# A change to a kernel

A Trainium2 kernel in raw Bass. Each change is traced through the code before it is run; then its result is given, and at the end why.

## The inputs

From the reference program:

~~~python
D_MODEL = 1024
BATCH = 1
SEQ = 1024
DEPTH = 2
N_MIXERS = 2
N_MLA = (DEPTH + 1) // 2
N_LRU = DEPTH // 2
MLA_HEADS = 8
QK_NOPE_DIM = 128
QK_ROPE_DIM = 64
V_HEAD_DIM = 128
Q_LORA_RANK = 384
KV_LORA_RANK = 256
ROPE_THETA = 10000.0
Q_BLOCK = 128
ATTN_SCALE = 1.0 / math.sqrt(QK_NOPE_DIM + QK_ROPE_DIM)
LRU_WIDTH = D_MODEL
LRU_BLOCKS = 8
LRU_BLOCK_SIZE = LRU_WIDTH // LRU_BLOCKS
CONV_WIDTH = 4
LRU_C = 8.0
FFN_HIDDEN = 4 * D_MODEL
NORM_EPS = 1e-6
kernel_name = "hybrid_mla_rglru_sandwich_trunk"
_drawn_inputs = setup_inputs
def setup_inputs(seed: int = 0) -> dict:
    key = jax.random.key(seed)
    ks = jax.random.split(key, 24)
    f32 = jnp.float32
    def nrm(k, shape, fan_in):
        return jax.random.normal(k, shape, f32) * (fan_in ** -0.5)
    def gain(k, shape):
        return 1.0 + 0.05 * jax.random.normal(k, shape, f32)
    x = jax.random.normal(ks[0], (BATCH, SEQ, D_MODEL), f32)
    positions = jnp.broadcast_to(jnp.arange(SEQ, dtype=jnp.int32), (BATCH, SEQ))
    mla_in = Q_LORA_RANK + KV_LORA_RANK + QK_ROPE_DIM
    u = jax.random.uniform(ks[14], (N_LRU, LRU_WIDTH), f32, 0.9, 0.999)
    s0 = u ** (1.0 / LRU_C)
    lam = jnp.log(s0) - jnp.log1p(-s0)
    return {
        "x": x,
        "positions": positions,
        "mix_pre_norm": gain(ks[1], (DEPTH, D_MODEL)),
        "mix_post_norm": gain(ks[2], (DEPTH, D_MODEL)),
        "ffn_pre_norm": gain(ks[3], (DEPTH, D_MODEL)),
        "ffn_post_norm": gain(ks[4], (DEPTH, D_MODEL)),
        "mla_w_in": nrm(ks[5], (N_MLA, D_MODEL, mla_in), D_MODEL),
        "mla_q_norm": gain(ks[6], (N_MLA, Q_LORA_RANK)),
        "mla_kv_norm": gain(ks[7], (N_MLA, KV_LORA_RANK)),
        "mla_w_uq": nrm(ks[8], (N_MLA, Q_LORA_RANK, MLA_HEADS * (QK_NOPE_DIM + QK_ROPE_DIM)), Q_LORA_RANK),
        "mla_w_ukv": nrm(ks[9], (N_MLA, KV_LORA_RANK, MLA_HEADS * (QK_NOPE_DIM + V_HEAD_DIM)), KV_LORA_RANK),
        "mla_w_o": nrm(ks[10], (N_MLA, MLA_HEADS * V_HEAD_DIM, D_MODEL), MLA_HEADS * V_HEAD_DIM),
        "lru_w_in": nrm(ks[11], (N_LRU, D_MODEL, 2 * LRU_WIDTH), D_MODEL),
        "lru_conv_w": nrm(ks[12], (N_LRU, CONV_WIDTH, LRU_WIDTH), CONV_WIDTH),
        "lru_conv_b": 0.01 * jax.random.normal(ks[13], (N_LRU, LRU_WIDTH), f32),
        "lru_w_a": nrm(ks[15], (N_LRU, LRU_BLOCKS, LRU_BLOCK_SIZE, LRU_BLOCK_SIZE), LRU_BLOCK_SIZE),
        "lru_b_a": 0.01 * jax.random.normal(ks[16], (N_LRU, LRU_WIDTH), f32),
        "lru_w_x": nrm(ks[17], (N_LRU, LRU_BLOCKS, LRU_BLOCK_SIZE, LRU_BLOCK_SIZE), LRU_BLOCK_SIZE),
        "lru_b_x": 0.01 * jax.random.normal(ks[18], (N_LRU, LRU_WIDTH), f32),
        "lru_lambda": lam,
        "lru_w_out": nrm(ks[19], (N_LRU, LRU_WIDTH, D_MODEL), LRU_WIDTH),
        "ffn_w_up": nrm(ks[20], (DEPTH, D_MODEL, FFN_HIDDEN), D_MODEL),
        "ffn_w_down": nrm(ks[21], (DEPTH, FFN_HIDDEN, D_MODEL), FFN_HIDDEN),
    }
def setup_inputs(seed=0):
    import zlib
    import numpy as np
    out = dict(_drawn_inputs(seed))
    spreads = {}
    factors = {'lru_conv_b': 4.212, 'lru_b_a': 63.146, 'lru_b_x': 24.706}
    for name, (base, spread) in spreads.items():
        noise = np.random.default_rng([zlib.crc32(name.encode()), seed]).standard_normal(out[name].shape)
        drawn = base * np.exp(spread * noise) if base else spread * noise
        out[name] = __import__('jax').numpy.asarray(drawn.astype(out[name].dtype))
    for name, factor in factors.items():
        out[name] = (out[name] * factor).astype(out[name].dtype)
    return out
~~~

## The kernel

This version passes the check below. Parts that the changes do not touch are left out, as marked.

~~~python
from collections import namedtuple
from contextlib import ExitStack
import numpy as np
import concourse.bass as bass
from concourse import mybir
F32 = mybir.dt.float32
F32R = mybir.dt.float32r
BF16 = mybir.dt.bfloat16
I32 = mybir.dt.int32
ACT = mybir.ActivationFunctionType
ALU = mybir.AluOpType
AX = mybir.AxisListType
P = 128
D = 1024
SEQ = 1024
TB = SEQ // P
KT = D // P
HALF = 512
NORM_EPS = 1e-6
HEADS = 8
# ... lines 21 to 26 left out
GH = 4
GROUPS = HEADS // GH
# ... lines 29 to 35 left out
CH = D // P
# ... lines 37 to 39 left out
KB = 1024
AT_HT = 7 * KB
AT_S = AT_HT + 64 * KB
AT_RAW = AT_S + 32 * KB
AT_W = AT_RAW + 16 * KB
def inverse_frequencies():
    return (ROPE_THETA ** (-np.arange(0, ROPE, 2) / ROPE)).astype(np.float32)
def trunk(nc, x, positions, inv_freq, gains, qkv_gain, w_in_q, w_in_kv, w_heads, w_rope, w_o,
          w_rec, w_gate, w_ax, lru_vec, w_out, w_up, w_down, out):
    base = (nc.sbuf_base + 31) // 32 * 32
    def at(name, shape, dtype, offset):
        return nc.alloc_sbuf_tensor_at(name, [P, *shape], dtype, offset=base + offset)
    with ExitStack() as ctx:
# ... lines 53 to 55 left out
        ps = ctx.enter_context(nc.psum_tensor("ps", [P, 8, HALF], F32))
        psf = ps[:].rearrange("p b n -> p (b n)")
# ... lines 58 to 69 left out
        hth = at("hth", [KT, SEQ], F32R, AT_HT)
        htl = at("htl", [KT, SEQ], F32R, AT_HT + 32 * KB)
        raw = at("raw", [4, D], F32, AT_RAW)
        rows = at("rows", [TB, D], F32, AT_S)
# ... lines 74 to 76 left out
        def f32(ap):
            return ap.bitcast(F32)
# ... lines 79 to 82 left out
        E = sems("end", "x_in0", "x_in1", "gain_in", "y_ready", "ss_y", "var_y", "rstd_y", "scaled", "x_new", "ss_x", "var_x",
                 "rstd_x", "hn", "turned", "ht_hi", "ht_lo", "x_out0", "x_out1")
        X_IN = sems("input", *(f"block{tb}" for tb in range(TB)))
        def pre(n, k):
            return TB * n + k
# ... lines 88 to 95 left out
        def x_block(n, tb):
            return rows[:, tb, :] if n == 0 else xt[:, tb % 2, :]
# ... lines 98 to 101 left out
        def end_loads(sp, n):
            if n == 0:
                sp.dma_start(rows[:, 0, :], x_src[0][0]).then_inc(x_loaded(0, 0)[0], 16)
                sp.dma_start(gain0[:], gains[0:1, :].partition_broadcast(P)).then_inc(E.gain_in, 16)
                for tb in range(1, TB):
                    if tb <= 3:
                        mla_in_loads(sp, [tb - 1])
                    sp.dma_start(rows[:, tb, :], x_src[0][tb]).then_inc(x_loaded(0, tb)[0], 16)
# ... lines 110 to 113 left out
            sp.dma_start(raw[:, GAIN, :], gains[2 * n - 1:2 * n, :].partition_broadcast(P)).then_inc(E.gain_in, 16)
            if n < 4:
                sp.dma_start(raw[:, GAIN + 1, :], gains[2 * n:2 * n + 1, :].partition_broadcast(P)).then_inc(E.gain_in, 16)
# ... lines 117 to 119 left out
        def end_sync(sp, n):
            for tb in range(TB):
                sp.wait_ge(E.x_new, post(n, tb + 1))
                sp.dma_start(x_dst[n][tb], xt[:, tb % 2, :]).then_inc(x_stored(n, tb)[0], 16)
                if tb + 2 < TB:
                    sp.wait_ge(*x_stored(n, tb))
                    if n < 4:
                        sp.wait_ge(E.hn, pre(n, tb + 1))
                    sp.dma_start(xt[:, tb % 2, :], x_src[n][tb + 2]).then_inc(x_loaded(n, tb + 2)[0], 16)
            sp.wait_ge(*x_stored(n, TB - 2))
# ... lines 130 to 144 stand in the diff
                act.activation(junk[:], rows[:, step, :], ACT.Square,
                               accum_out=stat[:, 0, n, step:step + 1]).then_inc(E.ss_y, 1)
            tb = step - 1
            if 0 <= tb < TB and n < 4:
# ... lines 149 to 154 left out
                act.wait_ge(E.ss_x, pre(n, tb))
                if n > 0:
# ... lines 157 to 167 stand in the diff
                pool.wait_ge(E.ss_y, post(n, step + 1))
                pool.tensor_scalar(stat[:, 1, n, col], stat[:, 0, n, col], 1.0 / D, NORM_EPS, ALU.mult, ALU.add).then_inc(E.var_y, 1)
# ... lines 170 to 172 left out
            if 0 <= tb < TB:
                col = slice(tb, tb + 1)
                if n < 4:
                    pool.wait_ge(E.ss_x, pre(n, tb + 1))
                    pool.tensor_scalar(stat[:, 4, n, col], stat[:, 3, n, col], 1.0 / D, NORM_EPS, ALU.mult, ALU.add).then_inc(E.var_x, 1)
                    pool.wait_ge(E.var_x, pre(n, tb + 1))
                    pool.tensor_tensor(stat[:, 5, n, col], stat[:, 4, n, col], power[:], ALU.pow).then_inc(E.rstd_x, 1)
            tb = step
            if n > 0 and tb < DVE_SUMS:
                pool.wait_ge(*x_loaded(n, tb))
# ... lines 183 to 188 stand in the diff
                    dve.wait_ge(E.gain_in, gains_loaded(n))
                dve.wait_ge(E.rstd_y, post(n, tb + 1))
                dve.scalar_tensor_tensor(out=rows[:, tb, :], in0=rows[:, tb, :], scalar=stat[:, 2, n, tb:tb + 1],
                                         in1=raw[:, GAIN, :], op0=ALU.mult, op1=ALU.mult).then_inc(E.scaled, 1)
                if tb >= DVE_SUMS:
# ... lines 194 to 196 left out
                    dve.tensor_tensor(xt[:, tb % 2, :], xt[:, tb % 2, :], rows[:, tb, :], ALU.add).then_inc(E.x_new, 1)
            tb = step - 1
            if 0 <= tb < TB and n < 4:
# ... lines 200 to 203 left out
                else:
                    dve.wait_ge(E.x_new, post(n, tb + 1))
# ... lines 206 to 217 stand in the diff
            pe.wait_ge(E.hn, pre(n, tb + 1))
            if n > 0 and tb >= TB - 2:
                pe.wait_ge(E.y_ready, post(n, tb + 1))
            elif tb >= 2:
                pe.wait_ge(E.ht_lo, pre(n, tb - 1))
            dst = turned_banks(n, tb)
            for f in range(KT):
                mm = pe.transpose(dst[:, f * P:(f + 1) * P], rows[:, tb, f * P:(f + 1) * P], ident[:])
            mm.then_inc(E.turned, 1)
# ... lines 227 to 234 left out
        aT = at("aT", [KT * SEQ], F32, AT_S)
        wo_h = [at(f"wo_h{k}", [D], F32R, AT_W + 8 * KB * k) for k in range(KT)]
# ... lines 237 to 271 stand in the diff
                blk = slice(tb * P, (tb + 1) * P)
                for c in range(D // HALF):
                    cut = slice(c * HALF, (c + 1) * HALF)
                    mm = three_passes(pe, ps[:, tb % 2 * 2 + c, :], hth[:, k, blk], htl[:, k, blk], wo_h[k][:, cut], wo_l[k][:, cut],
# ... lines 276 to 281 stand in the diff
                        pe.wait_ge(q.w_lo, k + 1)
                        pe.wait_ge(q.a_lo, k + 1)
                        product(0, k)
                        product(1, k)
                elif 2 <= step < TB:
                    pe.wait_ge(E.y_ready, post(n, step - 1))
                    for k in range(KT):
                        if step == TB // 2:
                            pe.wait_ge(q.a_lo, KT + k + 1)
# ... lines 291 to 294 left out
        dn_h = at("dn_h", [FG, D], F32R, AT_W + 32 * KB)
        dn_l = at("dn_l", [FG, D], F32R, AT_W + 48 * KB)
        up_h = [at(f"up_h{s}", [KT, P], F32R, AT_W + (72 - 8 * s) * KB) for s in range(2)]
        up_l = [at(f"up_l{s}", [KT, P], F32R, AT_W + (76 - 8 * s) * KB) for s in range(2)]
        relu = at("relu", [2, HALF], F32, AT_W + 80 * KB)
        squared = at("squared", [2, HALF], F32, AT_W + 84 * KB)
        MLP = {n: sems(f"mlp{n}", "raw_in0", "raw_in1", "raw_in2", "raw_in3", "w_hi", "w_lo", "up_done", "relu", "sq",
# ... lines 302 to 304 left out
        def mlp_loads_first(sp, n, layer, kinds):
            q = MLP[n]
            if "up" in kinds:
                sp.dma_start(raw[:, 0, :], w_up[layer, 0]).then_inc(q.raw_in0, 16)
                sp.dma_start(raw[:, 1, :], w_up[layer, 1]).then_inc(q.raw_in1, 16)
            if "down" in kinds:
                sp.dma_start(raw[:, 2, :], w_down[layer, 0]).then_inc(q.raw_in2, 16)
                sp.dma_start(raw[:, 3, :], w_down[layer, 1]).then_inc(q.raw_in3, 16)
        SPLITS = [("down", 0), ("down", 1), ("up", 2), ("down", 2), ("up", 3), ("down", 3), ("up", 4), ("up", 5)]
        UP_ORDER = [(0, 0), (1, 0), (0, 1), (1, 1), (2, 0), (2, 1), (3, 0), (3, 1)]
        def mlp_sync(sp, n, layer):
            q = MLP[n]
            ins = (q.raw_in0, q.raw_in1, q.raw_in2, q.raw_in3)
            def load(src, row, slot, split_before):
                sp.wait_ge(q.w_lo, split_before)
                sp.dma_start(raw[:, slot, :], src[layer, row]).then_inc(ins[slot], 16)
# ... lines 321 to 351 left out
        def mlp_scalar(act, n):
            q = MLP[n]
            def evacuate(g, *numbers):
                for i in numbers:
                    ft, half = UP_ORDER[i]
# ... lines 357 to 383 left out
        def mlp_vector(dve, n, early):
            q = MLP[n]
            def evacuate(g, *numbers):
                for i in numbers:
                    ft, half = UP_ORDER[i]
                    cut = slice(half * HALF, (half + 1) * HALF)
# ... lines 390 to 437 left out
        def mlp_up(pe, n, g, i):
            q = MLP[n]
            ft, half = UP_ORDER[i]
# ... lines 441 to 453 left out
        def mlp_tensor(pe, n, fills):
            q = MLP[n]
            def down(g, tb, bank_free):
# ... lines 457 to 460 left out
                for ft in range(FG):
                    if tb == 0:
                        pe.wait_ge(q.u_lo, 8 * g + UP_ORDER.index((ft, 1)) + 1)
                    for c in range(D // HALF):
                        cut = slice(c * HALF, (c + 1) * HALF)
# ... lines 466 to 516 left out
        IN_CHUNKS = [(w_in_q, wq_h, wq_l, 0), (w_in_q, wq_h, wq_l, 1), (w_in_q, wq_h, wq_l, 2),
# ... lines 518 to 523 left out
        def mla_in_loads(sp, chunks):
            for c in chunks:
                w, cut = IN_CHUNKS[c][0], in_cut(c)
# ... lines 527 to 534 left out
        def mla_in_split_hi(act, chunks):
            for c in chunks:
                w, hi, lo, i = IN_CHUNKS[c]
                cut = in_cut(c)
                act.wait_ge((A.raw_in0, A.raw_in1, A.raw_in2, A.raw_in3)[c % 4], 16 * (c // 4 + 1))
                act.activation(flat(hi)[:, cut], raw[:, c % 4, 0:cut.stop - cut.start], ACT.Copy).then_inc(A.w_hi, 1)
        def mla_in_split_lo(dve, chunks):
            for c in chunks:
                w, hi, lo, i = IN_CHUNKS[c]
                cut = in_cut(c)
# ... lines 545 to 550 left out
        def mla_in_scalar(act):
            for step in range(LATENT_LAG + 2 * TB + 1):
# ... lines 553 to 567 left out
                if i >= 1:
# ... lines 569 to 572 left out
                    src = ps[:, 2 + (i - 1) % 2, 0:tiles * P].rearrange("p (f t) -> p f t", f=tiles)
# ... lines 574 to 625 left out
        def mla_in_vector(dve):
            for step in range(LATENT_LAG + 2 * TB + 1):
# ... lines 628 to 645 left out
                if i >= 1:
                    tb, (rank, _, tiles, hi, lo) = (i - 1) % TB, latent_of(i - 1)
                    dst = slice(tb * P, (tb + 1) * P)
                    dve.wait_ge(A.hi, i)
                    src = ps[:, 2 + (i - 1) % 2, 0:tiles * P].rearrange("p (f t) -> p f t", f=tiles)
# ... lines 651 to 671 left out
            for c in range(2):
                cut = slice(c * HALF, (c + 1) * HALF)
# ... lines 674 to 735 left out
        B = sems("mla", "head_in0", "head_in1", "rope_in", "hw_hi", "hw_lo", "rw_hi", "rw_lo",
                 "rope_done", "rope_read", "qr", "qsplit_hi", "qsplit_lo", "rope_turned", "rope_copied",
                 "projected", "part_hi", "part_lo", "scores", "max", "neg_max", "exp", "inv", "probs",
                 "turned", "turned_hi", "turned_lo", "pv", "out_copied")
# ... lines 740 to 778 left out
        TURNS = 12 * GH
        SCORES = TB * GH
        OUTS = 2 * GH
# ... lines 782 to 787 left out
        def key_block(m):
            half, kb = (0, m) if m < 4 else (1, m - 4)
# ... lines 790 to 810 left out
        def part_of(step, j, i):
            cut = slice(i * HALF, (i + 1) * HALF)
# ... lines 813 to 817 left out
        def mla_scalar(act):
# ... lines 819 to 823 left out
            def rope_copy(g, t):
                for n in (2 * t, 2 * t + 1):
                    act.wait_ge(B.rope_turned, TB * g + n + 1)
                    src = ps[:, 4 + n % 2, :].rearrange("p (h t) -> p h t", h=GH)
# ... lines 828 to 873 left out
        def mla_vector(dve):
            def rotate(g, t):
                dve.wait_ge(B.rope_done, 4 * g + t + 1)
                src = ps[:, 2 * (t % 2), :].rearrange("p (b h r) -> p b h r", b=2, h=GH)
# ... lines 878 to 949 left out
        def mla_tensor(pe):
# ... lines 951 to 968 left out
            def project(g, step, j, i):
                n = projections(step, j, i)
                dst = proj_bank(n - 1)
# ... lines 972 to 976 left out
                cut = slice(i * HALF, (i + 1) * HALF)
# ... lines 978 to 993 left out
            def scores(g, j, i):
# ... lines 995 to 1003 left out
                for c in range(i // 4 + 1):
                    width = min(HALF, (i + 1) * P - c * HALF)
                    dst = ps[:, i % 2 * 2 + c, 0:width]
# ... lines 1007 to 1012 left out
            def turn(g, j, m):
                half, kb, q0 = key_block(m)
                n = 12 * j + m
                if m in (0, 4):
                    pe.wait_ge(B.probs, SCORES * g + TB * j + 4 * half + 4)
                if n >= 2:
                    pe.wait_ge(B.turned_lo, TURNS * g + n - 1)
                else:
                    pe.wait_ge(B.rope_copied, TB * g + TB)
                for q in range(q0 // P, 4):
                    mm = pe.transpose(ps[:, 4 + n % 2, q * P:(q + 1) * P], probs_of(4 * half + q, slice(kb * P, (kb + 1) * P)), ident[:])
                mm.then_inc(B.turned, 1)
            def pv(g, j, m):
                half, kb, q0 = key_block(m)
                n = 12 * j + m
                if kb == 0 and 2 * j + half > 0:
                    pe.wait_ge(B.out_copied, OUTS * g + 2 * j + half)
# ... lines 1030 to 1033 left out
                pe.wait_ge(B.turned_lo, TURNS * g + n + 1)
                mm = three_passes(pe, out_bank()[:, q0:HALF], v_h[:, kb, :], v_l[:, kb, :], pt_h[:, n % 2, q0:HALF],
                                  pt_l[:, n % 2, q0:HALF], kb == 0, m in (3, 11))
                mm.then_inc(B.pv, 1)
            pe.wait_ge(A.lo, 2 * TB)
            pe.wait_ge(A.k_lo, 2)
            with pe.Fori(0, GROUPS) as g:
                pe.wait_ge(B.rw_lo, g + 1)
                for step in TENSOR_STEPS:
# ... lines 1043 to 1053 left out
                    elif kind == "pv":
                        pv(g, *of)
                pe.wait_ge(B.out_copied, OUTS * g + OUTS)
        rec_h = at("rec_h", [KT, P], F32R, AT_W + 72 * KB)
# ... lines 1058 to 1080 stand in the diff
        V_CONV_B, V_B_A, V_B_X, V_LAM, V_DECAY, V_DECAY2 = range(CONV, VEC)
        L = sems("lru", "vec_in", "raw_in0", "raw_in1", "raw_in2", "w_hi", "first_lo", "w_lo", "setup", "tile_vec", "rec_done", "gate_done",
                 "ax_done", "rec_copied", "gated", "conv", "xc_hi", "xc_lo", "sigmoid", "tanh", "estimate", "root", "inv", "decay", "u",
                 "ix", "b", "scan", "out")
        def lru_loads_first(sp, kinds):
            if "rec" in kinds:
                sp.dma_start(raw[:, 0, :], w_rec[0]).then_inc(L.raw_in0, 16)
            if "gate" in kinds:
                sp.dma_start(raw[:, 1, :], w_gate[0]).then_inc(L.raw_in1, 16)
            if "ax" in kinds:
                sp.dma_start(raw[:, 2, 0:2 * P], w_ax[0]).then_inc(L.raw_in2, 16)
        def lru_sync(sp):
            def next_tile(n, row):
                for slot, (src, width, arrived) in enumerate(((w_rec, D, L.raw_in0), (w_gate, D, L.raw_in1), (w_ax, 2 * P, L.raw_in2))):
                    sp.wait_ge(*lru_split(n, slot))
                    sp.dma_start(raw[:, slot, 0:width], src[row]).then_inc(arrived, 16)
            next_tile(0, 1)
            with sp.Fori(1, CH - 1) as n:
                next_tile(n, sp.snap(n + 1))
        def lru_split(n, slot):
            return (L.first_lo, slot + 1) if isinstance(n, int) and n == 0 else (L.w_lo, 3 * n + slot - 2)
        LRU_WEIGHTS = {"rec": (0, rec_h, rec_l), "gate": (1, gw_h, gw_l), "ax": (2, ax_h, ax_l)}
        def lru_split_hi(act, n, which):
            slot, hi, lo = LRU_WEIGHTS[which]
            act.wait_ge((L.raw_in0, L.raw_in1, L.raw_in2)[slot], 16 * n + 16)
            act.activation(flat(hi), raw[:, slot, 0:flat(hi).shape[1]], ACT.Copy).then_inc(L.w_hi, 1)
        def lru_split_lo(engine, n, which):
            slot, hi, lo = LRU_WEIGHTS[which]
            engine.wait_ge(L.w_hi, 3 * n + slot + 1)
            engine.tensor_tensor(flat(lo), raw[:, slot, 0:flat(hi).shape[1]], f32(flat(hi)),
                                 ALU.subtract).then_inc(lru_split(n, slot)[0], 1)
# ... lines 1112 to 1117 stand in the diff
            act.wait_ge(L.vec_in, 16)
            act.activation(dtmp[:, 0, :], vec[:, :, V_LAM], ACT.Abs).then_inc(L.setup, 1)
            act.wait_ge(L.setup, 1)
            act.activation(dtmp[:, 1, :], dtmp[:, 0, :], ACT.Exp, scale=-1.0).then_inc(L.setup, 1)
            lru_split_hi(act, 0, "ax")
            def tile(n, last):
                act.wait_ge(L.rec_done, n + 1)
# ... lines 1125 to 1138 stand in the diff
                act.activation(tanh[:], rgate[:], ACT.Tanh, scale=tile_vec(V_DECAY)).then_inc(L.tanh, 1)
                act.activation(winv[:], rgate[:], ACT.Exp, scale=tile_vec(V_DECAY2)).then_inc(L.estimate, 1)
                act.wait_ge(L.tanh, n + 1)
                act.activation(root[:], tanh[:], ACT.Sqrt, scale=4.0).then_inc(L.root, 1)
                if not last:
                    lru_split_hi(act, n + 1, "ax")
            with act.Fori(0, CH - 1) as n:
                tile(n, False)
            tile(CH - 1, True)
# ... lines 1148 to 1169 left out
        def lru_vector(dve):
# ... lines 1171 to 1173 left out
            def convolve(n):
                cols = slice(n * VEC, (n + 1) * VEC) if isinstance(n, int) else bass.ds(n * VEC, VEC)
# ... lines 1176 to 1178 left out
                dve.tensor_scalar(xc[:], rec[:, PAD:PAD + SEQ], tile_vec(CONV - 1), tile_vec(V_CONV_B), ALU.mult, ALU.add).then_inc(L.conv, 1)
                for k in range(CONV - 1):
                    dve.wait_ge(L.conv, CONV * n + k + 1)
                    dve.scalar_tensor_tensor(out=xc[:], in0=rec[:, k:k + SEQ], scalar=tile_vec(k), in1=xc[:], op0=ALU.mult,
                                             op1=ALU.add).then_inc(L.conv, 1)
            def convolved_lo(n):
                dve.wait_ge(L.xc_hi, n + 1)
                dve.tensor_tensor(xc_l[:], xc[:], f32(xc_h[:]), ALU.subtract).then_inc(L.xc_lo, 1)
            def recur(n, last):
                dve.wait_ge(L.estimate, n + 1)
                dve.tensor_scalar(winv[:], winv[:], 0.5, 0.5, ALU.mult, ALU.add).then_inc(L.inv, 1)
                dve.wait_ge(L.inv, 3 * n + 1)
                dve.wait_ge(L.tanh, n + 1)
                dve.scalar_tensor_tensor(out=wtmp[:], in0=tanh[:], scalar=1.0, in1=winv[:], op0=ALU.add, op1=ALU.mult).then_inc(L.inv, 1)
                dve.wait_ge(L.inv, 3 * n + 2)
                dve.scalar_tensor_tensor(out=winv[:], in0=wtmp[:], scalar=2.0, in1=winv[:], op0=ALU.subtract, op1=ALU.mult).then_inc(L.inv, 1)
                dve.wait_ge(L.inv, 3 * n + 3)
                dve.wait_ge(L.root, n + 1)
                dve.scalar_tensor_tensor(out=bgate[:], in0=root[:], scalar=-1.0, in1=winv[:], op0=ALU.mult, op1=ALU.mult).then_inc(L.u, 1)
                if not last:
                    dve.wait_ge(L.ix, n + 1)
                    convolve(n + 1)
                dve.tensor_tensor(agate[:], tanh[:], winv[:], ALU.mult).then_inc(L.decay, 1)
                if not last:
# ... lines 1203 to 1219 stand in the diff
            pool.memset(rec[:, 0:PAD], 0.0).then_inc(L.out, 1)
            def tile(n, last):
                if not last:
                    lru_split_lo(pool, n + 1, "rec")
                    lru_split_lo(pool, n + 1, "gate")
                pool.wait_ge(L.sigmoid, 2 * n + 2)
                pool.tensor_tensor(igate[:], igate[:], xc[:], ALU.mult).then_inc(L.ix, 1)
                pool.wait_ge(L.u, n + 1)
                pool.wait_ge(L.ix, n + 1)
                pool.tensor_tensor(bgate[:], bgate[:], igate[:], ALU.mult).then_inc(L.b, 1)
                if not last:
                    lru_split_lo(pool, n + 1, "ax")
            with pool.Fori(0, CH - 1) as n:
                tile(n, False)
            tile(CH - 1, True)
        def lru_project(pe, n, which, halves):
            slot, wh, wl = LRU_WEIGHTS[which]
            banks, done = ((BANKS_REC, L.rec_done), (BANKS_GATE, L.gate_done))[slot]
            pe.wait_ge(*lru_split(n, slot))
            for half in halves:
                cut = slice(half * HALF, (half + 1) * HALF)
                for k in range(KT):
                    mm = three_passes(pe, ps[:, banks + half, :], wh[:, k, :], wl[:, k, :], hth[:, k, cut], htl[:, k, cut],
# ... lines 1243 to 1245 left out
        def lru_first(pe, which):
            pe.wait_ge(E.ht_lo, pre(2, TB - 2))
            lru_project(pe, 0, which, (0,))
        def lru_tensor(pe):
            def gates(n):
                pe.wait_ge(*lru_split(n, 2))
                pe.wait_ge(L.xc_lo, n + 1)
                for g, banks in ((0, BANKS_R), (1, BANKS_I)):
                    for half in range(2):
                        cut = slice(half * HALF, (half + 1) * HALF)
                        mm = three_passes(pe, ps[:, banks + half, :], ax_h[:, g, :], ax_l[:, g, :], xc_h[:, cut], xc_l[:, cut], True, True)
                mm.then_inc(L.ax_done, 1)
            pe.wait_ge(E.ht_lo, pre(2, TB))
            lru_project(pe, 0, "rec", (1,))
            lru_project(pe, 0, "gate", (1,))
            gates(0)
            with pe.Fori(1, CH) as n:
                lru_project(pe, n, "rec", (0, 1))
                lru_project(pe, n, "gate", (0, 1))
# ... lines 1265 to 1268 left out
        def _(sp):
            end_loads(sp, 0)
            mla_in_loads(sp, range(4, 6))
            sp.dma_start(vec[:, :, 0:VEC_IN], lru_vec).then_inc(L.vec_in, 16)
# ... lines 1273 to 1280 stand in the diff
            mlp_loads_first(sp, 2, 0, ("up",))
            end_sync(sp, 1)
            mlp_loads_first(sp, 2, 0, ("down",))
            mlp_sync(sp, 2, 0)
            sp.wait_ge(MLP[2].w_lo, 8 * MLP_GROUPS)
            end_loads(sp, 2)
            lru_loads_first(sp, ("rec", "gate"))
            sp.wait_ge(MLP[2].u_lo, 8 * MLP_GROUPS)
            end_x_loads(sp, 2)
            end_sync(sp, 2)
# ... lines 1291 to 1298 stand in the diff
            mlp_loads_first(sp, 4, 1, ("up",))
            end_sync(sp, 3)
            mlp_loads_first(sp, 4, 1, ("down",))
            mlp_sync(sp, 4, 1)
            sp.wait_ge(MLP[4].w_lo, 8 * MLP_GROUPS)
# ... lines 1304 to 1308 left out
        def _(act):
            mla_in_scalar(act)
            act.wait_ge(C.mask, 1)
# ... lines 1312 to 1318 stand in the diff
                    split_hi(act, MLP[2], mlp_first_up(2, EARLY.index(step)))
            mlp_scalar(act, 2)
            for step in range(STEPS):
                end_scalar(act, 2, step, None)
# ... lines 1323 to 1329 stand in the diff
                    split_hi(act, MLP[4], mlp_first_up(4, EARLY.index(step)))
            mlp_scalar(act, 4)
            for step in range(STEPS):
                end_scalar(act, 4, step, None)
        @block.vector
# ... lines 1335 to 1348 stand in the diff
                    split_lo(dve, MLP[4], mlp_first_up(4, EARLY.index(step)), EARLY.index(step) + 1)
            mlp_vector(dve, 4, lambda i: None)
# ... lines 1351 to 1374 left out
        def _(pe):
# ... lines 1376 to 1380 left out
            mlp_tensor(pe, 2, [lambda: lru_first(pe, "rec"), lambda: lru_first(pe, "gate")])
# ... lines 1382 to 1431 left out
~~~

## The check

Each version is built for the chip and then run in the instruction-level simulator with its race detector on. The run must end, and the outputs must be finite and agree with the reference within bounds. A version can fail by a data race, a semaphore race, a deadlock, NaN or inf, wrong values, a read of memory that it has not written, or a refusal by the build. The simulator fills memory that was never written with NaN and refuses most reads of bytes that still belong to an earlier tile.

## Change 1, to the kernel above

~~~diff
--- before.py
+++ after.py
@@ -130,15 +130,20 @@
             sp.wait_ge(*x_stored(n, TB - 1))
             if n < 4:
                 sp.wait_ge(E.hn, pre(n, TB))
-        DVE_SUMS = 6
+        DVE_SUMS = 7
         def turned_banks(n, tb):
             bank = tb % 2 * 2 + (0 if n > 0 and tb >= TB - 2 else 4)
             return psf[:, bank * HALF:bank * HALF + D]
         def end_scalar(act, n, step, copies):
+            if step < TB and copies:
+                act.wait_ge(copies, step + 1)
+                act.activation(rows[:, step, :], psf[:, step % 2 * D:step % 2 * D + D], ACT.Copy).then_inc(E.y_ready, 1)
+            tb = step - 2
+            if 0 <= tb < TB and n < 4:
+                act.wait_ge(E.turned, pre(n, tb + 1))
+                src = turned_banks(n, tb).rearrange("p (f t) -> p f t", f=KT)
+                act.activation(hth[:, :, tb * P:(tb + 1) * P], src, ACT.Copy).then_inc(E.ht_hi, 1)
             if step < TB and n > 0:
-                if copies:
-                    act.wait_ge(copies, step + 1)
-                    act.activation(rows[:, step, :], psf[:, step % 2 * D:step % 2 * D + D], ACT.Copy).then_inc(E.y_ready, 1)
                 act.wait_ge(E.y_ready, post(n, step + 1))
                 act.wait_ge(E.ss_x, pre(min(n, 3), max(0, step - 1)) if n < 4 else pre(3, TB))
                 act.wait_ge(E.ss_y, post(n, step))
@@ -157,11 +162,6 @@
                     act.wait_ge(E.ss_y, post(n, min(step + 1, TB)))
                 act.activation(junk[:], x_block(n, tb), ACT.Square,
                                accum_out=stat[:, 3, n, tb:tb + 1]).then_inc(E.ss_x, 1)
-            tb = step - 2
-            if 0 <= tb < TB and n < 4:
-                act.wait_ge(E.turned, pre(n, tb + 1))
-                src = turned_banks(n, tb).rearrange("p (f t) -> p f t", f=KT)
-                act.activation(hth[:, :, tb * P:(tb + 1) * P], src, ACT.Copy).then_inc(E.ht_hi, 1)
         def end_gpsimd(pool, n, step):
             if step < TB and n > 0:
                 col = slice(step, step + 1)
@@ -183,6 +183,12 @@
                 pool.wait_ge(E.scaled, post(n, tb + 1))
                 pool.tensor_tensor(xt[:, tb % 2, :], xt[:, tb % 2, :], rows[:, tb, :], ALU.add).then_inc(E.x_new, 1)
         def end_vector(dve, n, step):
+            tb = step - 2
+            if 0 <= tb < TB and n < 4:
+                dve.wait_ge(E.ht_hi, pre(n, tb + 1))
+                src = turned_banks(n, tb).rearrange("p (f t) -> p f t", f=KT)
+                dst = slice(tb * P, (tb + 1) * P)
+                dve.tensor_tensor(htl[:, :, dst], src, f32(hth[:, :, dst]), ALU.subtract).then_inc(E.ht_lo, 1)
             tb = step
             if tb < TB and n > 0:
                 if tb == 0:
@@ -206,12 +212,6 @@
                 dve.wait_ge(E.rstd_x, pre(n, tb + 1))
                 dve.scalar_tensor_tensor(out=rows[:, tb, :], in0=x_block(n, tb), scalar=stat[:, 5, n, tb:tb + 1],
                                          in1=gain0[:] if n == 0 else raw[:, GAIN + 1, :], op0=ALU.mult, op1=ALU.mult).then_inc(E.hn, 1)
-            tb = step - 2
-            if 0 <= tb < TB and n < 4:
-                dve.wait_ge(E.ht_hi, pre(n, tb + 1))
-                src = turned_banks(n, tb).rearrange("p (f t) -> p f t", f=KT)
-                dst = slice(tb * P, (tb + 1) * P)
-                dve.tensor_tensor(htl[:, :, dst], src, f32(hth[:, :, dst]), ALU.subtract).then_inc(E.ht_lo, 1)
         def end_tensor(pe, n, tb):
             if not 0 <= tb < TB or n == 4:
                 return
@@ -237,35 +237,69 @@
         wo_l = [at(f"wo_l{k}", [D], F32R, AT_W + 8 * KB * k + 4 * KB) for k in range(KT)]
         PROJ = {n: sems(f"proj{n}", "raw_in0", "raw_in1", "raw_in2", "raw_in3", "w_hi", "w_lo", "a_hi", "a_lo", "y_done")
                 for n in (1, 3)}
-        def proj_loads(sp, n, w, chunks):
-            q = PROJ[n]
-            for k in chunks:
-                if k >= 4:
-                    sp.wait_ge(q.w_lo, k - 3)
-                sp.dma_start(raw[:, k % 4, :], w[k]).then_inc((q.raw_in0, q.raw_in1, q.raw_in2, q.raw_in3)[k % 4], 16)
-        def proj_scalar(act, n, w_free, w_free_count, a_done, a_count):
-            q = PROJ[n]
-            act.wait_ge(w_free, w_free_count)
+        PROJ_SLOTS = {1: 4, 3: 3}
+        def proj_arrival(n, k):
+            q, slots = PROJ[n], PROJ_SLOTS[n]
+            return (q.raw_in0, q.raw_in1, q.raw_in2, q.raw_in3)[k % slots], 16 * (k // slots + 1)
+        def proj_loads(sp, n, w):
+            slots = PROJ_SLOTS[n]
             for k in range(KT):
-                act.wait_ge((q.raw_in0, q.raw_in1, q.raw_in2, q.raw_in3)[k % 4], 16 * (k // 4 + 1))
-                act.activation(wo_h[k][:], raw[:, k % 4, :], ACT.Copy).then_inc(q.w_hi, 1)
-                if k == 0:
-                    act.wait_ge(a_done, a_count)
-                act.activation(hth[:, k, 0:HALF], aT[:, k * SEQ:k * SEQ + HALF], ACT.Copy).then_inc(q.a_hi, 1)
+                if k >= slots:
+                    sp.wait_ge(PROJ[n].w_lo, k - slots + 1)
+                sp.dma_start(raw[:, k % slots, :], w[k]).then_inc(proj_arrival(n, k)[0], 16)
+        def proj_w_hi(act, n, *ks):
+            for k in ks:
+                act.wait_ge(*proj_arrival(n, k))
+                act.activation(wo_h[k][:], raw[:, k % PROJ_SLOTS[n], :], ACT.Copy).then_inc(PROJ[n].w_hi, 1)
+        def proj_w_lo(dve, n, *ks):
+            for k in ks:
+                dve.wait_ge(PROJ[n].w_hi, k + 1)
+                dve.tensor_tensor(wo_l[k][:], raw[:, k % PROJ_SLOTS[n], :], f32(wo_h[k][:]), ALU.subtract).then_inc(PROJ[n].w_lo, 1)
+        def proj_a_hi(act, n, half, *ks):
+            for k in ks:
+                cut = slice(half * HALF, (half + 1) * HALF)
+                act.activation(hth[:, k, cut], aT[:, k * SEQ + cut.start:k * SEQ + cut.stop], ACT.Copy).then_inc(PROJ[n].a_hi, 1)
+        def proj_a_lo(dve, n, half, *ks):
+            for k in ks:
+                cut = slice(half * HALF, (half + 1) * HALF)
+                dve.wait_ge(PROJ[n].a_hi, KT * half + k + 1)
+                dve.tensor_tensor(htl[:, k, cut], aT[:, k * SEQ + cut.start:k * SEQ + cut.stop], f32(hth[:, k, cut]),
+                                  ALU.subtract).then_inc(PROJ[n].a_lo, 1)
+        def proj1_scalar(act):
+            act.wait_ge(B.pv, TURNS * GROUPS)
+            proj_w_hi(act, 1, 0)
+            act.wait_ge(B.out_copied, OUTS * GROUPS)
+            proj_a_hi(act, 1, 0, 0)
+            for k in range(1, KT):
+                proj_w_hi(act, 1, k)
+                proj_a_hi(act, 1, 0, k)
+            proj_a_hi(act, 1, 1, *range(KT))
+            act.wait_ge(PROJ[1].a_lo, 2 * KT)
+        def proj1_vector(dve):
             for k in range(KT):
-                act.activation(hth[:, k, HALF:SEQ], aT[:, k * SEQ + HALF:(k + 1) * SEQ], ACT.Copy).then_inc(q.a_hi, 1)
-            act.wait_ge(q.a_lo, 2 * KT)
-        def proj_vector(dve, n):
-            q = PROJ[n]
-            for k in range(KT):
-                dve.wait_ge(q.w_hi, k + 1)
-                dve.tensor_tensor(wo_l[k][:], raw[:, k % 4, :], f32(wo_h[k][:]), ALU.subtract).then_inc(q.w_lo, 1)
-                dve.wait_ge(q.a_hi, k + 1)
-                dve.tensor_tensor(htl[:, k, 0:HALF], aT[:, k * SEQ:k * SEQ + HALF], f32(hth[:, k, 0:HALF]), ALU.subtract).then_inc(q.a_lo, 1)
-            for k in range(KT):
-                dve.wait_ge(q.a_hi, KT + k + 1)
-                dve.tensor_tensor(htl[:, k, HALF:SEQ], aT[:, k * SEQ + HALF:(k + 1) * SEQ], f32(hth[:, k, HALF:SEQ]),
-                                  ALU.subtract).then_inc(q.a_lo, 1)
+                proj_w_lo(dve, 1, k)
+                proj_a_lo(dve, 1, 0, k)
+            proj_a_lo(dve, 1, 1, *range(KT))
+        def proj3_scalar(act):
+            proj_w_hi(act, 3, 3)
+            act.wait_ge(L.out, CH)
+            proj_a_hi(act, 3, 0, 6)
+            act.wait_ge(L.ix, CH)
+            proj_w_hi(act, 3, 4)
+            act.wait_ge(L.b, CH)
+            proj_w_hi(act, 3, 5)
+            act.wait_ge(L.out, CH + 1)
+            proj_w_hi(act, 3, 6)
+            proj_a_hi(act, 3, 0, 7)
+            proj_w_hi(act, 3, 7)
+            proj_a_hi(act, 3, 1, *range(KT))
+            act.wait_ge(PROJ[3].a_lo, 2 * KT)
+        def proj3_vector(dve):
+            proj_a_lo(dve, 3, 0, 6)
+            proj_w_lo(dve, 3, 4, 5, 6)
+            proj_a_lo(dve, 3, 0, 7)
+            proj_w_lo(dve, 3, 7)
+            proj_a_lo(dve, 3, 1, *range(KT))
         def proj_tensor(pe, n, fills):
             q = PROJ[n]
             def product(tb, k):
@@ -276,6 +310,8 @@
                                       k == 0, k == KT - 1)
                 if k == KT - 1:
                     mm.then_inc(q.y_done, 1)
+            if n == 3:
+                pe.wait_ge(L.sigmoid, 2 * CH)
             for step in range(STEPS):
                 if step == 0:
                     for k in range(KT):
@@ -1058,23 +1094,21 @@
         rec_l = at("rec_l", [KT, P], F32R, AT_W + 76 * KB)
         gw_h = at("gw_h", [KT, P], F32R, AT_W + 64 * KB)
         gw_l = at("gw_l", [KT, P], F32R, AT_W + 68 * KB)
-        ax_h = at("ax_h", [2, P], F32R, AT_W + 8 * KB)
-        ax_l = at("ax_l", [2, P], F32R, AT_W + 9 * KB)
-        xc_h = at("xc_h", [SEQ], F32R, AT_W + 10 * KB)
-        xc_l = at("xc_l", [SEQ], F32R, AT_W + 14 * KB)
+        ax_h = at("ax_h", [2, P], F32R, AT_W + 24 * KB)
+        ax_l = at("ax_l", [2, P], F32R, AT_W + 25 * KB)
+        xc_h = at("xc_h", [SEQ], F32R, AT_W + 26 * KB)
+        xc_l = at("xc_l", [SEQ], F32R, AT_W + 30 * KB)
         PAD = CONV - 1
-        rec = at("rec", [SEQ + 8], F32, AT_W + 18 * KB)
-        o = AT_W + 23 * KB
-        xc = at("xc", [SEQ], F32, o)
-        gate = at("gate", [SEQ], F32, o + 4 * KB)
-        rgate = at("rgate", [SEQ], F32, o + 8 * KB)
-        igate = at("igate", [SEQ], F32, o + 12 * KB)
-        tanh = at("tanh", [SEQ], F32, o + 16 * KB)
-        root = at("root", [SEQ], F32, o + 20 * KB)
-        winv = at("winv", [SEQ], F32, o + 24 * KB)
-        wtmp = at("wtmp", [SEQ], F32, o + 28 * KB)
-        agate = at("agate", [SEQ], F32, o + 32 * KB)
-        bgate = at("bgate", [SEQ], F32, o + 36 * KB)
+        rec = at("rec", [SEQ + 8], F32, AT_W + 34 * KB)
+        xc = at("xc", [SEQ], F32, AT_W + 39 * KB)
+        igate = at("igate", [SEQ], F32, AT_W + 43 * KB)
+        tanh = at("tanh", [SEQ], F32, AT_W + 47 * KB)
+        root = at("root", [SEQ], F32, AT_W + 51 * KB)
+        winv = at("winv", [SEQ], F32, AT_W + 55 * KB)
+        wtmp = at("wtmp", [SEQ], F32, AT_W + 59 * KB)
+        rgate = at("rgate", [SEQ], F32, AT_W + 80 * KB)
+        bgate = at("bgate", [SEQ], F32, AT_W + 84 * KB)
+        agate = at("agate", [SEQ], F32, AT_RAW + 12 * KB)
         vec = at("vec", [CH, VEC], F32, 6304)
         tilev = at("tilev", [VEC], F32, 6624)
         dtmp = at("dtmp", [5, CH], F32, 6688)
@@ -1112,6 +1146,8 @@
         BANKS_REC, BANKS_GATE, BANKS_R, BANKS_I = 4, 6, 0, 2
         def pair(b):
             return psf[:, b * HALF:b * HALF + D]
+        def at_tile(n):
+            return aT[:, n * SEQ:(n + 1) * SEQ] if isinstance(n, int) else aT[:, bass.ds(n * SEQ, SEQ)]
         def tile_vec(k):
             return tilev[:, k:k + 1]
         def lru_scalar(act):
@@ -1125,14 +1161,19 @@
                 act.activation(rec[:, PAD:PAD + SEQ], pair(BANKS_REC), ACT.Copy).then_inc(L.rec_copied, 1)
                 if not last:
                     lru_split_hi(act, n + 1, "rec")
+                else:
+                    proj_w_hi(act, 3, 0, 1, 2)
                 act.wait_ge(L.conv, CONV * n + CONV)
                 act.activation(xc_h[:], xc[:], ACT.Copy).then_inc(L.xc_hi, 1)
                 act.wait_ge(L.gate_done, n + 1)
-                act.wait_ge(L.out, n + 1)
-                act.activation(gate[:], pair(BANKS_GATE), ACT.Gelu_apprx_tanh).then_inc(L.gated, 1)
+                act.activation(at_tile(n), pair(BANKS_GATE), ACT.Gelu_apprx_tanh).then_inc(L.gated, 1)
                 if not last:
                     lru_split_hi(act, n + 1, "gate")
+                else:
+                    act.wait_ge(L.out, CH - 1)
+                    proj_a_hi(act, 3, 0, *range(6))
                 act.wait_ge(L.ax_done, n + 1)
+                act.wait_ge(L.out, n + 1)
                 act.activation(rgate[:], pair(BANKS_R), ACT.Sigmoid, bias=tile_vec(V_B_A)).then_inc(L.sigmoid, 1)
                 act.activation(igate[:], pair(BANKS_I), ACT.Sigmoid, bias=tile_vec(V_B_X)).then_inc(L.sigmoid, 1)
                 act.wait_ge(L.sigmoid, 2 * n + 1)
@@ -1203,17 +1244,20 @@
                     convolved_lo(n + 1)
                 dve.wait_ge(L.decay, 2 * n + 1)
                 dve.tensor_scalar(agate[:], agate[:], 2.0, 1.0, ALU.mult, ALU.add).then_inc(L.decay, 1)
+                if last:
+                    proj_w_lo(dve, 3, 3)
                 dve.wait_ge(L.decay, 2 * n + 2)
                 dve.wait_ge(L.b, n + 1)
                 dve.tensor_tensor_scan(rgate[:], agate[:], bgate[:], 0.0, ALU.mult, ALU.add).then_inc(L.scan, 1)
                 dve.wait_ge(L.scan, n + 1)
                 dve.wait_ge(L.gated, n + 1)
-                dst = aT[:, n * SEQ:(n + 1) * SEQ] if last else aT[:, bass.ds(n * SEQ, SEQ)]
-                dve.tensor_tensor(dst, gate[:], rgate[:], ALU.mult).then_inc(L.out, 1)
+                dve.tensor_tensor(at_tile(n), at_tile(n), rgate[:], ALU.mult).then_inc(L.out, 1)
             convolve(0)
             convolved_lo(0)
             with dve.Fori(0, CH - 1) as n:
                 recur(n, False)
+            proj_w_lo(dve, 3, 0, 1, 2)
+            proj_a_lo(dve, 3, 0, *range(6))
             recur(CH - 1, True)
         def lru_gpsimd(pool):
             pool.wait_ge(MLP[2].down_done, TB * MLP_GROUPS)
@@ -1273,8 +1317,7 @@
             mla_loads(sp)
             sp.wait_ge(B.hw_lo, HEADS)
             sp.wait_ge(B.pv, TURNS * GROUPS)
-            proj_loads(sp, 1, w_o, range(2))
-            proj_loads(sp, 1, w_o, range(2, KT))
+            proj_loads(sp, 1, w_o)
             sp.wait_ge(PROJ[1].w_lo, KT)
             end_loads(sp, 1)
             end_x_loads(sp, 1)
@@ -1291,8 +1334,7 @@
             lru_loads_first(sp, ("ax",))
             lru_sync(sp)
             sp.wait_ge(L.w_lo, 3 * CH - 3)
-            proj_loads(sp, 3, w_out, range(4))
-            proj_loads(sp, 3, w_out, range(4, KT))
+            proj_loads(sp, 3, w_out)
             sp.wait_ge(PROJ[3].w_lo, KT)
             end_loads(sp, 3)
             end_x_loads(sp, 3)
@@ -1312,7 +1354,7 @@
             act.activation(identr[:], ident[:], ACT.Copy).then_inc(C.rounded, 1)
             act.activation(maskr[:], mask[:], ACT.Copy).then_inc(C.rounded, 1)
             mla_scalar(act)
-            proj_scalar(act, 1, B.pv, TURNS * GROUPS, B.out_copied, OUTS * GROUPS)
+            proj1_scalar(act)
             for step in range(STEPS):
                 end_scalar(act, 1, step, PROJ[1].y_done)
                 if step in EARLY:
@@ -1323,7 +1365,7 @@
                 if step in EARLY:
                     lru_split_hi(act, 0, ("rec", "gate")[EARLY.index(step)])
             lru_scalar(act)
-            proj_scalar(act, 3, L.out, CH + 1, L.out, CH + 1)
+            proj3_scalar(act)
             for step in range(STEPS):
                 end_scalar(act, 3, step, PROJ[3].y_done)
                 if step in EARLY:
@@ -1335,14 +1377,14 @@
         def _(dve):
             mla_in_vector(dve)
             mla_vector(dve)
-            proj_vector(dve, 1)
+            proj1_vector(dve)
             for step in range(STEPS):
                 end_vector(dve, 1, step)
                 if step in EARLY:
                     split_lo(dve, MLP[2], mlp_first_up(2, EARLY.index(step)), EARLY.index(step) + 1)
             mlp_vector(dve, 2, lambda i: lru_split_lo(dve, 0, ("rec", "gate")[i]))
             lru_vector(dve)
-            proj_vector(dve, 3)
+            proj3_vector(dve)
             for step in range(STEPS):
                 end_vector(dve, 3, step)
                 if step in EARLY:
~~~

### Trace

1. Hunks in order.
 - `DVE_SUMS` 6→7. In `end_scalar` the `ht_hi` copy moves between the y copy and the squares. In `end_vector` the `ht_lo` subtract moves to the front. Touches `rows`, `hth`, `htl`, turned banks, `E.*`.
 - The projection helpers are split up; `PROJ_SLOTS` gives n=3 three raw slots. Touches `raw`, `wo_h`, `wo_l`, `aT`, `hth`, `htl`, `PROJ[n]`.
 - `proj_tensor` gains a wait on `L.sigmoid` for n=3.
 - The LRU buffers move to AT_W+24..63 and 80..88 KB. `agate` goes to `AT_RAW + 12 * KB`, and `gate` disappears.
 - `at_tile` is new: the Gelu result is written into `aT`, and the `L.out` wait moves down. The last tile prefetches `wo_h` 0-2 and `hth` 0-5.
 - DVE gets matching lo-parts around `recur(CH - 1, True)`.
 - Call sites follow.

2. `DVE_SUMS = 7`. Blocks 0..6 are now added by Pool, and block 7 by DVE. Both increment `E.x_new`. Can DVE's increment for block 7 overtake Pool's for block 6? `x_loaded(n,7)` follows only `x_stored(n,5)` and hn of block 5, so it gives no order against Pool's add 6. The deciding lines are the three left out before `dve.tensor_tensor(xt...)`. The condition is written on `DVE_SUMS` and the hand-over from Pool to DVE existed before at 5→6, with the same lack of order from loading. A wait there is a function of `tb` and would carry over; this stays unseen. Liveness: Pool's add 6 needs `scaled` 7, made in DVE step 6, before DVE step 7. No cycle.

3. Reordered `end_scalar`. At step s ACT does copy(s), ht_hi(s-2), ss_y(s), ss_x(s-1). ht_hi(s-2) needs turned(s-2), which needs hn(s-2), made in DVE step s-1 from rstd_x(s-2), itself from ss_x(s-2) in ACT step s-1. hn(s-2), rstd_x(s-2) and ss_x(s-2) lie in earlier steps. DVE at step s now begins with ht_lo(s-2), which needs only ht_hi(s-2).
 First trips: steps 0 and 1 skip both. Step 2 takes block 0: turned(0), hn(0) from DVE step 1. Step 9 takes block 7: turned(7) waits `E.y_ready` post 8, the copy in ACT step 7. Could PE be stuck before turned(s-2) on something behind DVE's new front wait? The product at step s waits `y_ready` for block s-2, copied in ACT step s-2. turned(tb) waits ht_lo of block tb-2, two steps back. No cycle appears in the printed lines; lines 291-294 place the transposes and are left out.

4. Data in the same reorder. `hth`/`htl` block s-2 is written after turned(s-2), which follows that block's projection through y and hn. Turned banks are reused only after ht_lo of two blocks earlier, and DVE reads them after `ht_hi`, so no bank meets two engines. `junk` and the sums keep their relative order and waits. Closed.

5. Projection 1. Slots stay 4: `k - slots + 1` equals the old `k - 3`, arrivals equal 16*(k//4+1), and ACT order w_hi 0, a_hi 0, w_hi 1, a_hi 1... is unchanged. Closed.

6. New LRU layout in KB from AT_W: ax 24-26, xc_h 26-30, xc_l 30-34, rec 34-38 plus 32 bytes, xc 39-43, igate 43-47, tanh 47-51, root 51-55, winv 55-59, wtmp 59-63, gw 64-72, rec_h/l 72-80, rgate 80-84, bgate 84-88. No two overlap. rec's pad is now on `dn_h`; its memset waits `MLP[2].down_done` at `TB * MLP_GROUPS`, after the last down product. rgate and bgate sit on `xt`, `relu` and `squared`; the squares feed `u_lo`, which PE awaits before the down products, and SP awaits end 2's `xt` stores before the first ax load, which ACT awaits. ACT also waits `y_ready` for all eight blocks of end 2 before LRU. Closed.

7. `agate` is bytes 12-16 KB of `raw`, slot 3. Does a DMA land there meanwhile? `lru_sync` uses slots 0, 1, 2. `proj_loads(sp, 3, w_out)` uses k % 3, so 0..2. Old gains in that slot are read no later than hn of end 2. DVE itself waits `ht_hi` for block 7, which descends from that hn, so the read has completed. The next load into slot 3 is `end_loads(sp, 3)` after `PROJ[3].w_lo` reaches 8. w_lo 7 follows w_hi 7, which ACT issues after `L.out` 9, which follows the last scan. Closed.

8. Gelu into `aT`. Tile n writes 4 KB at row n, the `rows` block n. The last readers are end 2's transposes, and ACT awaited `E.turned` for all 8 in `ht_hi`. Each tile has its own row, so dropping the earlier `L.out` wait before Gelu creates no overwrite. The wait still stands before rgate, igate, tanh, winv and root: tile 0 needs 1 (the memset), tile 3 needs 4, tile 7 needs 8. DVE multiplies in place after `L.gated` n+1; same-address elementwise input and output are safe. `bass.ds` on ACT uses ACT's own loop variable. The multiply's operands are fp32 SBUF, legal.

9. Loads for projection 3. SP waits `L.w_lo` 21 = 3*7, so hi and lo parts of LRU tile 7 have read slots 0-2. k=0,1,2 then go out; k=3 waits w_lo 1 (slot 0, arrival 32), k=4 waits 2, k=5 waits 3, k=6 waits 4 (slot 0, arrival 48), k=7 waits 5 (slot 1, arrival 48). Each wait covers the previous tenant of its slot, and w_lo follows w_hi, so both readers are done. One load per arrival semaphore is in flight, which meets the Trainium skill's DMA warning that two in flight may fill one count.

10. Early pieces. wo 0-2 occupy 0-24 KB, empty in the LRU. ACT in tile 7 waits `gate_done` 8 before writing `hth` k 0-5, so PE has finished all LRU reads of `hth`; PE issues rec before gate, and the skill says matmuls complete in program order. The line attaching `gate_done` is left out, but Gelu already reads both halves behind it. `L.out` 7 means memset plus tiles 0..5: exactly `aT` 0..5. DVE's a_lo waits a_hi 1..6, after the same point.

11. Late pieces by bytes.
 - wo 3 (24-32) covers ax, xc_h and half xc_l: ACT awaited `ax_done` 8; DVE follows w_hi 4.
 - wo_h 4 (32-36) covers xc_l and rec: `ax_done` 8, `L.conv` 32. wo_l 4 (36-40) meets xc at 39; Pool's last xc read is `L.ix` 8, awaited.
 - wo 5 (40-48) covers xc, igate and 1 KB of tanh: `L.b` 8 ends igate. The tanh part is wo_l, written by DVE after `L.root` and its own `L.decay` wait.
 - wo 6 and 7 (48-64) follow `L.out` 9.
 a_hi 6 reads `aT` 6 after `L.out` 8; a_hi 7 after 9. Nothing is early.

12. Liveness of that tail. DVE before `recur(7)` needs w_hi 1-3 and a_hi 1-6, for which ACT needs `L.out` 7; `recur(6)` already made it 8. DVE's w_lo 3 sits before the scan and needs w_hi 4, ACT's first `proj3_scalar` act, requiring load 3 (w_lo 1) only. ACT's w_hi 6 needs load 6, w_lo 4: made before the scan. w_hi 7 needs w_lo 5, from DVE's k=4, which follows a_hi 7 only on ACT, not on DVE. No cycle. Counts of w_lo and a_lo run in k order, as PE expects.

13. PE. Projection 3 writes banks 0-3, which are BANKS_R and BANKS_I. `L.sigmoid` 16 means both last sigmoids have read them. Without this the early w_lo/a_lo would have allowed a collision; the wait closes it.

14. Weighing: no fault found. The riskiest access is wo_l 4 over xc, closed by `act.wait_ge(L.ix, CH)`, together with PE on banks 0-3, closed by `pe.wait_ge(L.sigmoid, 2 * CH)`. The residue is the unseen `x_new` hand-over in step 2, where a semaphore race would show first. Forecast: it passes.

Verdict before the run: it passes the check (chance of passing: 85 in 100).

### Result

The version passed the check.

## Why change 1 passed

A near version failed with a data race:

~~~text
RaceCondition: Single-core race (core 0)
WRITE(raw_63) without proper synchronization with prior op WRITE(agate_159) which is DVE instruction #958, but this WRITE is only synchronized with DVE instructions through #952. The current op is SDMA packets on HWDGE queue of SP (qSPDynamicHW) engines 0,1,2,3,4,5,6,7,8,9,10,11,12,13,14,15 (#164 on engine 0).
Prior Instruction I-3434 : DVE TensorTensor out=[dt.float32@agate_159_set:[[1024, 128], [1, 1024]]] in=[dt.float32@tanh_153_set:[[1024, 128], [1, 1024]], dt.float32@winv_155_set:[[1024, 128], [1, 1024]]] op=AluOpType.mult  update:S[lru_decay]++1
[cut]
~~~

From that version to this one (the hunks that bear on the fault; 10 others are left out):

~~~diff
--- before.py
+++ after.py
@@ -238,33 +238,67 @@
         PROJ = {n: sems(f"proj{n}", "raw_in0", "raw_in1", "raw_in2", "raw_in3", "w_hi", "w_lo", "a_hi", "a_lo", "y_done")
                 for n in (1, 3)}
-        def proj_loads(sp, n, w, chunks):
-            q = PROJ[n]
-            for k in chunks:
-                if k >= 4:
-                    sp.wait_ge(q.w_lo, k - 3)
-                sp.dma_start(raw[:, k % 4, :], w[k]).then_inc((q.raw_in0, q.raw_in1, q.raw_in2, q.raw_in3)[k % 4], 16)
-        def proj_scalar(act, n, w_free, w_free_count, a_done, a_count):
-            q = PROJ[n]
-            act.wait_ge(w_free, w_free_count)
+        PROJ_SLOTS = {1: 4, 3: 3}
+        def proj_arrival(n, k):
+            q, slots = PROJ[n], PROJ_SLOTS[n]
+            return (q.raw_in0, q.raw_in1, q.raw_in2, q.raw_in3)[k % slots], 16 * (k // slots + 1)
+        def proj_loads(sp, n, w):
+            slots = PROJ_SLOTS[n]
             for k in range(KT):
-                act.wait_ge((q.raw_in0, q.raw_in1, q.raw_in2, q.raw_in3)[k % 4], 16 * (k // 4 + 1))
-                act.activation(wo_h[k][:], raw[:, k % 4, :], ACT.Copy).then_inc(q.w_hi, 1)
-                if k == 0:
-                    act.wait_ge(a_done, a_count)
-                act.activation(hth[:, k, 0:HALF], aT[:, k * SEQ:k * SEQ + HALF], ACT.Copy).then_inc(q.a_hi, 1)
+                if k >= slots:
+                    sp.wait_ge(PROJ[n].w_lo, k - slots + 1)
+                sp.dma_start(raw[:, k % slots, :], w[k]).then_inc(proj_arrival(n, k)[0], 16)
+        def proj_w_hi(act, n, *ks):
+            for k in ks:
+                act.wait_ge(*proj_arrival(n, k))
+                act.activation(wo_h[k][:], raw[:, k % PROJ_SLOTS[n], :], ACT.Copy).then_inc(PROJ[n].w_hi, 1)
+        def proj_w_lo(dve, n, *ks):
+            for k in ks:
+                dve.wait_ge(PROJ[n].w_hi, k + 1)
+                dve.tensor_tensor(wo_l[k][:], raw[:, k % PROJ_SLOTS[n], :], f32(wo_h[k][:]), ALU.subtract).then_inc(PROJ[n].w_lo, 1)
+        def proj_a_hi(act, n, half, *ks):
+            for k in ks:
+                cut = slice(half * HALF, (half + 1) * HALF)
+                act.activation(hth[:, k, cut], aT[:, k * SEQ + cut.start:k * SEQ + cut.stop], ACT.Copy).then_inc(PROJ[n].a_hi, 1)
+        def proj_a_lo(dve, n, half, *ks):
+            for k in ks:
+                cut = slice(half * HALF, (half + 1) * HALF)
+                dve.wait_ge(PROJ[n].a_hi, KT * half + k + 1)
+                dve.tensor_tensor(htl[:, k, cut], aT[:, k * SEQ + cut.start:k * SEQ + cut.stop], f32(hth[:, k, cut]),
+                                  ALU.subtract).then_inc(PROJ[n].a_lo, 1)
+        def proj1_scalar(act):
+            act.wait_ge(B.pv, TURNS * GROUPS)
+            proj_w_hi(act, 1, 0)
+            act.wait_ge(B.out_copied, OUTS * GROUPS)
+            proj_a_hi(act, 1, 0, 0)
+            for k in range(1, KT):
+                proj_w_hi(act, 1, k)
+                proj_a_hi(act, 1, 0, k)
+            proj_a_hi(act, 1, 1, *range(KT))
+            act.wait_ge(PROJ[1].a_lo, 2 * KT)
+        def proj1_vector(dve):
             for k in range(KT):
-                act.activation(hth[:, k, HALF:SEQ], aT[:, k * SEQ + HALF:(k + 1) * SEQ], ACT.Copy).then_inc(q.a_hi, 1)
-            act.wait_ge(q.a_lo, 2 * KT)
-        def proj_vector(dve, n):
-            q = PROJ[n]
-            for k in range(KT):
-                dve.wait_ge(q.w_hi, k + 1)
-                dve.tensor_tensor(wo_l[k][:], raw[:, k % 4, :], f32(wo_h[k][:]), ALU.subtract).then_inc(q.w_lo, 1)
-                dve.wait_ge(q.a_hi, k + 1)
-                dve.tensor_tensor(htl[:, k, 0:HALF], aT[:, k * SEQ:k * SEQ + HALF], f32(hth[:, k, 0:HALF]), ALU.subtract).then_inc(q.a_lo, 1)
-            for k in range(KT):
-                dve.wait_ge(q.a_hi, KT + k + 1)
-                dve.tensor_tensor(htl[:, k, HALF:SEQ], aT[:, k * SEQ + HALF:(k + 1) * SEQ], f32(hth[:, k, HALF:SEQ]),
-                                  ALU.subtract).then_inc(q.a_lo, 1)
+                proj_w_lo(dve, 1, k)
+                proj_a_lo(dve, 1, 0, k)
+            proj_a_lo(dve, 1, 1, *range(KT))
+        def proj3_scalar(act):
+            proj_w_hi(act, 3, 3)
+            act.wait_ge(L.out, CH)
+            proj_a_hi(act, 3, 0, 6)
+            act.wait_ge(L.ix, CH)
+            proj_w_hi(act, 3, 4)
+            act.wait_ge(L.b, CH)
+            proj_w_hi(act, 3, 5)
+            act.wait_ge(L.out, CH + 1)
+            proj_w_hi(act, 3, 6)
+            proj_a_hi(act, 3, 0, 7)
+            proj_w_hi(act, 3, 7)
+            proj_a_hi(act, 3, 1, *range(KT))
+            act.wait_ge(PROJ[3].a_lo, 2 * KT)
+        def proj3_vector(dve):
+            proj_a_lo(dve, 3, 0, 6)
+            proj_w_lo(dve, 3, 4, 5, 6)
+            proj_a_lo(dve, 3, 0, 7)
+            proj_w_lo(dve, 3, 7)
+            proj_a_lo(dve, 3, 1, *range(KT))
         def proj_tensor(pe, n, fills):
             q = PROJ[n]
@@ -1291,6 +1335,5 @@
             lru_sync(sp)
             sp.wait_ge(L.w_lo, 3 * CH - 3)
-            proj_loads(sp, 3, w_out, range(4))
-            proj_loads(sp, 3, w_out, range(4, KT))
+            proj_loads(sp, 3, w_out)
             sp.wait_ge(PROJ[3].w_lo, KT)
             end_loads(sp, 3)
~~~

The rule comes from the code's offsets. `agate` is placed at `AT_RAW + 12 * KB`, and `raw` starts at `AT_RAW` with 4 KB per slot, so `agate` is slot 3 of `raw`. No DMA may fill that slot while the LRU still uses it.

The near version ran `proj_loads(sp, 3, w_out, range(4))` straight after `sp.wait_ge(L.w_lo, 3 * CH - 3)`. That wait, for 21, counts only the LRU weight splits in slots 0 to 2. Chunk k=3 went to `raw[:, k % 4, :]`, slot 3, with no `w_lo` wait, since `if k >= 4` excluded it. The message names this pair: the SP queue's write of `raw_63` against DVE's `agate = tanh * winv`, with the DMA ordered only through DVE #952 and the write being #958. It does not say which tile or chunk; chunk 3 is likely, the first one sent to that slot.

Here `PROJ_SLOTS = {1: 4, 3: 3}` with `raw[:, k % slots, :]` keeps projection 3 in slots 0 to 2. Chunk 3 now goes to slot 0 behind `sp.wait_ge(PROJ[n].w_lo, k - slots + 1)`. `end_loads(sp, 3)` follows `PROJ[3].w_lo` at 8, whose late splits wait for `L.out` 9.

The trace in hindsight. The forecast was right. Step 7 decided it: slot 3 is `agate`, and three slots keep projection 3 off it.

Step 4 is incomplete: "Turned banks are reused only after ht_lo of two blocks earlier" leaves out a wait. For `n > 0 and tb >= TB - 2`, blocks 6 and 7 use banks 0 to 3, and PE waits `pe.wait_ge(E.y_ready, post(n, tb + 1))` instead. Step 3's general "turned(tb) waits ht_lo of block tb-2" fails for the same two blocks, though the step names the other wait for block 7.

Step 12's "which follows a_hi 7 only on ACT, not on DVE" does not hold of DVE's k=4 split. Counted by k, ACT issues w_hi 4 before a_hi 7 and DVE runs that split before a_lo 7, so it follows a_hi 7 on neither engine. The conclusion that there is no cycle stands.

Step 2 (the Pool to DVE hand-over), step 3 (the transposes' place), step 6 (the path from `squared` to `u_lo`), step 7 (`GAIN` is not printed) and step 10 (`gate_done`) rested on left-out lines. The pass settles these for the simulator only; the chip was not run.

To carry over. When a scratch buffer is laid over one slot of a DMA staging buffer, list every load that can pick that slot and check that its wait covers the scratch buffer's last use, not only the slots' previous loads.
